# A change to a kernel

A Trainium2 kernel in raw Bass. Each change is traced through the code before it is run; then its result is given, and at the end why.

## The inputs

From the reference program:

~~~python
D_MODEL = 1024
BATCH = 1
SEQ = 256
DEPTH = 1
CHUNK = 64
N_META = 16
POOL_WIDTH = 512
POOL_WINDOWS = (2, 4, 8, 16)
POOL_GROUPS = len(POOL_WINDOWS)
POOL_GROUP_DIM = POOL_WIDTH // POOL_GROUPS
POOL_OUT_DIM = D_MODEL // POOL_GROUPS
CONV_WIDTH = 512
CONV_KERNEL = 31
N_BRANCHES = 2
IN_COLS = POOL_WIDTH + 2 * CONV_WIDTH + N_BRANCHES * D_MODEL
N_EXPERTS = 32
TOP_K = 4
D_EXPERT = D_MODEL
SWIGLU_LIMIT = 7.0
SWIGLU_ALPHA = 1.702
MOE_BLOCK = 256
RMS_EPS = 1e-5
LN_EPS = 1e-5
kernel_name = "hybrid_pool_conformerconv_moe_block"
_drawn_inputs = setup_inputs
def setup_inputs(seed: int = 0) -> dict:
    key = jax.random.key(seed)
    ks = jax.random.split(key, 24)
    f32 = jnp.float32
    n = lambda k, s, sc: jax.random.normal(k, s, f32) * sc
    L_ = DEPTH
    return {
        "x": n(ks[0], (BATCH, SEQ, D_MODEL), 1.0),
        "meta_tokens": n(ks[1], (N_META, D_MODEL), 1.0),
        "norm_mix_g": 1.0 + n(ks[2], (L_, D_MODEL), 0.05),
        "w_in": n(ks[3], (L_, D_MODEL, IN_COLS), D_MODEL ** -0.5),
        "b_in": n(ks[4], (L_, IN_COLS), 0.02),
        "w_pool_grp": n(ks[5], (L_, POOL_GROUPS, POOL_GROUP_DIM, POOL_OUT_DIM), POOL_GROUP_DIM ** -0.5),
        "pool_scale": 1.0 + n(ks[6], (L_, D_MODEL), 0.1),
        "w_dwconv": n(ks[7], (L_, CONV_KERNEL, CONV_WIDTH), CONV_KERNEL ** -0.5),
        "b_dwconv": n(ks[8], (L_, CONV_WIDTH), 0.02),
        "conv_ln_g": 1.0 + n(ks[9], (L_, CONV_WIDTH), 0.05),
        "conv_ln_b": n(ks[10], (L_, CONV_WIDTH), 0.02),
        "w_pw2": n(ks[11], (L_, CONV_WIDTH, D_MODEL), CONV_WIDTH ** -0.5),
        "b_pw2": n(ks[12], (L_, D_MODEL), 0.02),
        "w_out": n(ks[13], (L_, D_MODEL, D_MODEL), D_MODEL ** -0.5),
        "norm_ffn_g": 1.0 + n(ks[14], (L_, D_MODEL), 0.05),
        "router_w": n(ks[15], (L_, D_MODEL, N_EXPERTS), D_MODEL ** -0.5),
        "router_b": n(ks[16], (L_, N_EXPERTS), 0.01),
        "w_gate_up": n(ks[17], (L_, N_EXPERTS, D_MODEL, 2 * D_EXPERT), D_MODEL ** -0.5),
        "b_gate_up": n(ks[18], (L_, N_EXPERTS, 2 * D_EXPERT), 0.02),
        "w_down": n(ks[19], (L_, N_EXPERTS, D_EXPERT, D_MODEL), D_EXPERT ** -0.5),
        "b_down": n(ks[20], (L_, N_EXPERTS, D_MODEL), 0.02),
        "norm_final_g": 1.0 + n(ks[21], (D_MODEL,), 0.05),
    }
def setup_inputs(seed=0):
    import zlib
    import numpy as np
    out = dict(_drawn_inputs(seed))
    spreads = {}
    factors = {'b_gate_up': 5.768, 'b_down': 6.568}
    for name, (base, spread) in spreads.items():
        noise = np.random.default_rng([zlib.crc32(name.encode()), seed]).standard_normal(out[name].shape)
        drawn = base * np.exp(spread * noise) if base else spread * noise
        out[name] = __import__('jax').numpy.asarray(drawn.astype(out[name].dtype))
    for name, factor in factors.items():
        out[name] = (out[name] * factor).astype(out[name].dtype)
    return out
~~~

## The kernel

This version passes the check below. Parts that the changes do not touch are left out, as marked.

~~~python
from contextlib import ExitStack
import concourse.bass as bass
from concourse import mybir
ALU = mybir.AluOpType
ACT = mybir.ActivationFunctionType
F32 = mybir.dt.float32
I32 = mybir.dt.int32
U32 = mybir.dt.uint32
AX_X = mybir.AxisListType.X
P = 128
RMS_EPS = 1e-5
LN_EPS = 1e-5
SWIGLU_LIMIT = 7.0
SWIGLU_ALPHA = 1.702
TOP_K = 4
POOL_WINDOWS = (2, 4, 8, 16)
SLOTS = 64
def block_kernel(nc, x, meta_tokens, norm_mix_g, w_in, b_in, w_pool_grp, pool_scale, w_dwconv, b_dwconv,
                 conv_ln_g, conv_ln_b, w_pw2, b_pw2, w_out, norm_ffn_g, router_w, router_b, w_gate_up,
                 b_gate_up, w_down, b_down, norm_final_g, out):
    SEQ, D = x.shape[1], x.shape[2]
    META = meta_tokens.shape[0]
    L = SEQ + META
    CW = w_dwconv.shape[2]
    TAPS = w_dwconv.shape[1]
    E = router_w.shape[2]
    F = w_down.shape[2]
    KC = D // P
    FC = F // P
    CC = CW // P
    TT = SEQ // P
    PAIRS = E // 2
    PAD = TAPS - 1 - META
    LP = L + PAD
    assert (KC, FC, CC, TT, E) == (8, 8, 4, 2, 32) and PAD >= 0
    with ExitStack() as ctx:
        def sb(name, shape, dt=F32):
            return ctx.enter_context(nc.sbuf_tensor(name, shape, dt))
        def sem(name):
            return ctx.enter_context(nc.semaphore(name))
# ... lines 41 to 43 left out
        hs = sb("hs", [P, TT, D])
        mix = sb("mix", [P, 8, 256])
        work = sb("work", [P, 2, 512])
        sig = sb("sig", [P, 512])
        acts = sb("acts", [P, 2, 512])
        pick = sb("pick", [P, TT, 2 * SLOTS])
        weigh = sb("weigh", [P, TT, 2, 2, SLOTS])
# ... lines 51 to 54 left out
        ident = sb("ident", [P, P])
        iota = sb("iota", [P, 2 * SLOTS])
        ss = sb("ss", [P, 8])
        rstd = sb("rstd", [P, 8])
# ... lines 59 to 66 left out
        most = sb("most", [1, 1])
        flag = sb("flag", [1, 1], I32)
        ps = ctx.enter_context(nc.psum_tensor("ps", [P, 8, 512], F32))
        weighf = weigh[:, :, :, :, :].rearrange("p a b c d -> p (a b c d)")
        ones = weighf[:, 0:P]
        earlier = weighf[:, P:2 * P]
        logits = weighf[:, 256:256 + TT * E].rearrange("p (t e) -> p t e", t=TT)
        expl = weighf[:, 320:320 + TT * E].rearrange("p (t e) -> p t e", t=TT)
        rb = weighf[:, 384:384 + E]
        xg = mix[:, 0:4, :].rearrange("p a b -> p (a b)").rearrange("p (c s) -> p c s", s=2 * SLOTS)
        actT = mix[:, 4:8, :].rearrange("p a b -> p (a b)").rearrange("p (i b s) -> p i b s", i=2, b=FC // 2)
        junk_ffn = work[:, :, :].rearrange("p a b -> p (a b)")
        dnf = dn_ring[:, :, :].rearrange("p a b -> p (a b)")
        cut = [0]
        def take(a, b):
            o = cut[0]
            cut[0] += a * b
            assert cut[0] <= 8 * D
            return dnf[:, o:o + a * b].rearrange("p (a b) -> p a b", b=b)
        xnT = take(KC, L)
        glu = take(CC, LP)
        uT = take(CC, L)
        wpool = take(CC, 256)
        conv = take(CC, SEQ)
        sumA = take(CC, L)
        sq = sumA[:, :, :].rearrange("p a b -> p (a b)")[:, 0:CC * SEQ].rearrange("p (a b) -> p a b", b=SEQ)
        cvsig = uT[:, :, :].rearrange("p a b -> p (a b)")[:, 0:CC * SEQ].rearrange("p (a b) -> p a b", b=SEQ)
        hT = xnT[:, :, 0:SEQ]
        rw = take(KC, E)
        chosen = take(TT * TOP_K, E).rearrange("p (t k) e -> p t k e", t=TT)
        lnr = spread[:, 0, :]
        workf = work[:, :, :].rearrange("p a b -> p (a b)")
        gtsig = workf[:, 0:3 * L].rearrange("p (a b) -> p a b", b=L)
        sumB = workf[:, 0:3 * L].rearrange("p (a b) -> p a b", b=L)
        gasig = acts[:, :, :].rearrange("p a b -> p (a b)").rearrange("p (a b) -> p a b", b=SEQ)
        stage = acts[:, 0, 0:2 * P].rearrange("p (a b) -> p a b", b=P)
        gbsig = hs[:, :, :].rearrange("p a b -> p (a b)").rearrange("p (a b) -> p a b", b=SEQ)
        mixf = mix[:, :, :].rearrange("p a b -> p (a b)")
        meta = mixf[0:META, 0:D]
        junk = mixf[:, D:2 * D]
        rows = {}
        n = 0
# ... lines 109 to 114 left out
        ON_ACT = ("b_in", "g_mix", "b_dw", "ln_g")
        ON_SP = ("ln_b", "b_pw2", "scale", "g_ffn")
        def col(name, m, k=1):
            o = rows[name][0] + m
            return par[:, 0, o:o + k]
        def tap(k, c):
            return par[:, 1, k * CC + c:k * CC + c + 1]
        def wide(ap, k, w):
            return ap.unsqueeze(2).to_broadcast([P, k, w])
        def bank(b, a, w):
            return ps[:, b, 0:a * w].rearrange("p (a w) -> p a w", w=w)
        BLOCKS = [("v", CW, 12), ("gt", 2 * CW, 14), ("u", 0, 0), ("gA", 3 * CW, 2), ("gA", 3 * CW + 512, 4),
                  ("gB", 3 * CW + D, 6), ("gB", 3 * CW + D + 512, 8)]
        def win_block(i):
            s = BLOCKS[i][2]
            return gu_ring[:, s:s + 2, :].rearrange("p a b -> p (a b)").rearrange("p (k n) -> p k n", n=512)
# ... lines 131 to 135 left out
        x_in = [sem(f"x_in{t}") for t in range(TT)]
        meta_in = sem("meta_in")
# ... lines 138 to 150 left out
        scaled = sem("scaled")
# ... lines 152 to 174 left out
        cvsig_ready = sem("cvsig_ready")
        silu_ready = sem("silu_ready")
        pw2_done = sem("pw2_done")
        yb_gated = sem("yb_gated")
        mix_ready = sem("mix_ready")
        wout_done = sem("wout_done")
        hs_turned = sem("hs_turned")
        hT_ready = sem("hT_ready")
        logits_done = sem("logits_done")
        logits_ready = sem("logits_ready")
        top_ready = sem("top_ready")
        topi_ready = sem("topi_ready")
        topf_ready = sem("topf_ready")
        negmax_ready = sem("negmax_ready")
        exp_ready = sem("exp_ready")
        chosen_step = sem("chosen_step")
        esum_ready = sem("esum_ready")
        erec_ready = sem("erec_ready")
        prefix_done = sem("prefix_done")
        place_a = sem("place_a")
        place_ready = sem("place_ready")
        gates_ready = sem("gates_ready")
        most_ready = sem("most_ready")
        flag_ready = sem("flag_ready")
        gu_in = [sem(f"gu_in{j}") for j in range(16)]
        dn_in = [sem(f"dn_in{j}") for j in range(4)]
        bias_in = [sem(f"bias_in{i}") for i in range(2)]
        gu_used = sem("gu_used")
        dn_used = sem("dn_used")
        pick_made = sem("pick_made")
        weigh_made = sem("weigh_made")
# ... lines 206 to 217 left out
        h_added = sem("h_added")
# ... lines 219 to 222 left out
        AHEAD = (11, 9, 7, 5, 3, 1)
        NP = 28
        STEPS = PAIRS + 2 * E
        block = ctx.enter_context(nc.Block())
        @block.sync
        def _(sp):
            for t in range(TT):
                sp.dma_start(h[:, t, :], x[0, t * P:(t + 1) * P, :]).then_inc(x_in[t], 16)
            sp.dma_start(meta, meta_tokens).then_inc(meta_in, 16)
            sp.wait_ge(stage_clear, 1)
            for name in ON_SP:
# ... lines 234 to 237 left out
            def load_block(i, j, part):
                c0 = BLOCKS[i][1]
                w = 512 // part
                for q in range(part):
                    sp.dma_start(win_block(i)[:, :, q * w:(q + 1) * w],
                                 w_in[0, :, c0 + q * w:c0 + (q + 1) * w].rearrange("(k p) n -> p k n", p=P)
                                 ).then_inc(win_in[j + q], 16)
# ... lines 245 to 247 left out
            for i in range(2, 7):
                load_block(i, i + 1, 1)
            sp.dma_start(rw[:, :, :], router_w[0].rearrange("(k p) e -> p k e", p=P)).then_inc(router_in, 16)
            sp.dma_start(rb[:, :], router_b[0].partition_broadcast(P)).then_inc(router_in, 16)
            sp.dma_start(pw2_sb, w_pw2[0].rearrange("(c p) n -> p c n", p=P)).then_inc(pw2_in, 16)
            sp.wait_ge(proj_done, 8)
            sp.dma_start(wout_sb, w_out[0].rearrange("(c p) n -> p c n", p=P)).then_inc(wout_in, 16)
            def load_gu(e, j):
                k = j % KC
                sp.dma_start(gu_ring[:, j, :], w_gate_up[0, e, k * P:(k + 1) * P, :]).then_inc(gu_in[j], 16)
            def load_dn(e, f):
                sp.dma_start(dn_ring[:, f, :].rearrange("p (j n) -> p j n", j=2),
                             w_down[0, e, 2 * f * P:2 * (f + 1) * P, :].rearrange("(j p) n -> p j n", p=P)
                             ).then_inc(dn_in[f], 16)
            def load_bias(e, i):
                sp.dma_start(bias[0:4, i, :], b_gate_up[0, e, :].rearrange("(r c) -> r c", c=512)
                             ).then_inc(bias_in[i], 16)
                sp.dma_start(bias[4:6, i, :], b_down[0, e, :].rearrange("(r c) -> r c", c=512)
                             ).then_inc(bias_in[i], 16)
            load_bias(0, 0)
            load_bias(1, 1)
            for j in range(16):
                if j < 10 and j % 2 == 0:
                    sp.wait_ge(proj_done, 12 + 4 * (j // 2))
                if j == 10:
                    sp.wait_ge(pw2_done, 4)
                if j == 12:
                    sp.wait_ge(wout_done, 4)
                load_gu(j // KC, j)
            sp.wait_ge(logits_done, TT)
            sp.wait_ge(place_ready, 1)
            sp.wait_ge(gates_ready, TT)
            for f in range(4):
                load_dn(0, f)
            def load_gu_of(e, i, n, k):
                sp.wait_ge(gu_used, 16 * (n - 1) + i * KC + k + 1)
                load_gu(e, i * KC + k)
            def load_bias_of(e, i, n):
                sp.wait_ge(dn_used, 8 * (n - 1) + 4 * i + 1)
                load_bias(e, i)
            def load_dn_of(e, i, n):
                for f in range(4):
                    sp.wait_ge(dn_used, 8 * n + 4 * (i - 1) + f + 1)
                    load_dn(e, f)
            def load_step(n, ahead=0):
                for j in range(2 * KC):
                    if j == ahead:
                        load_dn_of(2 * n - 1, 1, n - 1)
                    load_gu_of(2 * n + j // KC, j // KC, n, j % KC)
                    if j == max(KC - 1, ahead - 1):
                        load_bias_of(2 * n, 0, n)
                load_bias_of(2 * n + 1, 1, n)
                load_dn_of(2 * n, 0, n)
# ... lines 301 to 304 left out
            load_dn_of(E - 1, 1, PAIRS - 1)
            sp.wait_ge(flag_ready, 1)
            over = sp.value_load(flag[0:1, 0:1], min_val=0, max_val=1)
            with sp.If(over):
# ... lines 309 to 325 left out
        def _(pool):
            nc.gpsimd.memset(ident[:], 0.0).then_inc(consts_a, 1)
            nc.gpsimd.memset(ones[:], 1.0).then_inc(consts_a, 1)
            nc.gpsimd.memset(seg[:, :, :], 0.0).then_inc(consts_a, 1)
            pool.wait_ge(consts_a, 1)
# ... lines 331 to 333 left out
            nc.gpsimd.affine_select(out=seg[:, :, :], in_=seg[:, :, :], compare_op=ALU.not_equal, fill=1.0, base=0,
                                    pattern=[[-1, 6], [0, SLOTS]], channel_multiplier=1).then_inc(consts_made, 1)
            nc.gpsimd.affine_select(out=earlier[:], in_=ones[:], compare_op=ALU.is_gt, fill=0.0, base=0,
                                    pattern=[[1, P]], channel_multiplier=-1).then_inc(consts_made, 1)
            nc.gpsimd.iota(iota[:], pattern=[[1, 2 * SLOTS]], base=0, channel_multiplier=0,
                           allow_small_or_imprecise_dtypes=True).then_inc(consts_made, 1)
            pool.wait_ge(proj_read, 12)
            pool.wait_ge(glu_ready, 4)
            src, dst = uT, sumA
            for lv in range(4):
# ... lines 344 to 349 left out
                nc.gpsimd.tensor_tensor(dst[:, lv - do:CC - do, lo:L], src[:, lv - so:CC - so, lo:L],
                                        src[:, lv - so:CC - so, lo - w:L - w], ALU.add).then_inc(pool_step, 1)
                src, dst = (sumA, sumB) if lv % 2 == 0 else (sumB, sumA)
            pool.wait_ge(pool_step, 4)
            for g, w in enumerate(POOL_WINDOWS):
                s = (sumA[:, g, META:L] if g % 2 == 0 else sumB[:, g - 1, META:L])
                nc.gpsimd.tensor_scalar(s, s, 1.0 / w, None, ALU.mult).then_inc(pool_step, 1)
            for g in range(CC):
                s = (sumA[:, g, META:L] if g % 2 == 0 else sumB[:, g - 1, META:L])
                pool.wait_ge(pool_step, 5 + g)
                nc.gpsimd.tensor_tensor(uT[:, g, META:L], s, uT[:, g, META:L], ALU.subtract).then_inc(pooled, 1)
            for m in range(KC):
                pool.wait_ge(proj_read, 12 + m + 1)
# ... lines 363 to 366 left out
        def _(act):
# ... lines 368 to 371 left out
            def root(i, k, rows_=P):
                act.wait_ge(meaned, k)
                nc.scalar.activation(ss[0:rows_, i:i + 1], ss[0:rows_, i:i + 1], ACT.Sqrt).then_inc(rooted, 1)
            for i in range(TT + 1):
                root(i, i + 1, P if i < TT else META)
            def evacuate(n, dst, func, name, m, w=SEQ):
                act.wait_ge(proj_done, n + 1)
                nc.scalar.activation(dst, ps[:, n % 4, 0:w], func, bias=col("b_in", m)).then_inc(proj_read, 1)
            act.wait_ge(par_ready, 1)
            for c in range(CC):
# ... lines 382 to 419 left out
            def step(n):
                act.wait_ge(turned, n + 1)
                nc.scalar.activation(spread[:, :, :], bank(6, 2, SEQ), ACT.Copy).then_inc(spread_ready, 1)
                for i in range(2):
                    act.wait_ge(clamped, 4 * n + 2 * i + 1)
                    nc.scalar.activation(sig[:, :], work[:, 0, :], ACT.Sigmoid, scale=SWIGLU_ALPHA
                                         ).then_inc(sig_ready, 1)
                    act.wait_ge(act_turned, 2 * n + i + 1)
                    nc.scalar.activation(actT[:, i, :, :], bank(4 + i, FC // 2, P), ACT.Copy).then_inc(actT_ready, 1)
                for i in range(2):
                    act.wait_ge(dn_used, 8 * n + 4 * (i + 1))
                    nc.scalar.activation(acts[:, i, :], ps[:, 6 + i, :], ACT.Copy).then_inc(y_ready, 1)
            with act.Fori(0, PAIRS) as n:
                step(n)
            act.wait_ge(h_added, 4 * PAIRS + 4)
            act.wait_ge(flag_ready, 1)
            over = act.value_load(flag[0:1, 0:1], min_val=0, max_val=1)
            with act.If(over):
                with act.Fori(PAIRS, STEPS) as n:
                    step(n)
                act.wait_ge(h_added, 4 * STEPS + 4)
            for t in range(TT):
                root(5 + t, 2 * TT + 1 + t + 1)
        @block.vector
        def _(dve):
            nc.vector.memset(stage, 0.0).then_inc(stage_clear, 1)
            nc.vector.memset(glu[:, :, 0:PAD], 0.0).then_inc(pads_made, 1)
            def mean(i, k, src, scratch, rows_=P):
                if k > 1:
                    dve.wait_ge(squared, k - 1)
                nc.vector.scalar_tensor_tensor(scratch, src, 1.0, src, ALU.mult, ALU.mult,
                                               accum_out=ss[0:rows_, i:i + 1]).then_inc(squared, 1)
                dve.wait_ge(squared, k)
                nc.vector.tensor_scalar(ss[0:rows_, i:i + 1], ss[0:rows_, i:i + 1], 1.0 / D, RMS_EPS, ALU.mult,
                                        ALU.add).then_inc(meaned, 1)
            def invert(i, k, rows_=P):
                dve.wait_ge(rooted, k)
                nc.vector.reciprocal(rstd[0:rows_, i:i + 1], ss[0:rows_, i:i + 1]).then_inc(inverted, 1)
                dve.wait_ge(inverted, k)
            for i in range(TT + 1):
                if i < TT:
                    dve.wait_ge(x_in[i], 16)
                    mean(i, i + 1, h[:, i, :], junk)
                else:
                    dve.wait_ge(meta_in, 16)
                    mean(i, i + 1, meta, junk[0:META, :], META)
            dve.wait_ge(par_turned, 1)
            nc.vector.tensor_copy(par[:, :, :], bank(2, 2, P)).then_inc(par_ready, 1)
            dve.wait_ge(par_ready, 1)
            for i in range(TT + 1):
                if i < TT:
                    invert(i, i + 1)
                    nc.vector.tensor_scalar(hs[:, i, :], h[:, i, :], rstd[:, i:i + 1], None, ALU.mult
                                            ).then_inc(scaled, 1)
                else:
                    invert(i, i + 1, META)
                    nc.vector.tensor_scalar(meta, meta, rstd[0:META, i:i + 1], None, ALU.mult).then_inc(scaled, 1)
            for q in range(2 * TT):
                t, hf = q // 2, q % 2
                dve.wait_ge(x_turned, q + 1)
                nc.vector.tensor_tensor(xnT[:, 4 * hf:4 * hf + 4, META + t * P:META + (t + 1) * P], bank(4 + q, 4, P),
                                        wide(col("g_mix", 4 * hf, 4), 4, P), ALU.mult).then_inc(xnT_ready, 1)
            dve.wait_ge(x_turned, 2 * TT + 1)
            nc.vector.tensor_tensor(xnT[:, :, 0:META], bank(0, KC, META), wide(col("g_mix", 0, KC), KC, META),
                                    ALU.mult).then_inc(xnT_ready, 1)
            for c in range(CC):
                dve.wait_ge(proj_read, 4 + c + 1)
                nc.vector.tensor_tensor(glu[:, c, PAD:LP], glu[:, c, PAD:LP], gtsig[:, c % 3, :], ALU.mult
                                        ).then_inc(glu_ready, 1)
            dve.wait_ge(pads_made, 1)
            dve.wait_ge(glu_ready, 4)
            for k in range(TAPS):
                for c in range(CC):
                    if k == 0:
                        ins = nc.vector.tensor_scalar(conv[:, c, :], glu[:, c, 0:SEQ], tap(0, c), col("b_dw", c),
                                                      ALU.mult, ALU.add)
                    else:
# ... lines 497 to 501 left out
            nc.vector.scalar_tensor_tensor(conv, ps[:, 4, 0:SEQ].unsqueeze(1).to_broadcast([P, CC, SEQ]), -1.0 / CW,
                                           conv, ALU.mult, ALU.add).then_inc(centred, 1)
            dve.wait_ge(var_summed, 1)
            nc.vector.tensor_scalar(lnr, ps[:, 5, 0:SEQ], 1.0 / CW, LN_EPS, ALU.mult, ALU.add
# ... lines 506 to 511 left out
            dve.wait_ge(cvsig_ready, 1)
            nc.vector.tensor_tensor(conv, conv, cvsig, ALU.mult).then_inc(silu_ready, 1)
            dve.wait_ge(proj_read, NP)
            dve.wait_ge(ya_gated, KC)
            for q in range(KC // 2):
                dve.wait_ge(pw2_done, q + 1)
                for m in (2 * q, 2 * q + 1):
                    nc.vector.scalar_tensor_tensor(gbsig[:, m, :], ps[:, 4 + q, (m % 2) * SEQ:(m % 2 + 1) * SEQ],
                                                   col("b_pw2", m), gbsig[:, m, :], ALU.add, ALU.mult
                                                   ).then_inc(yb_gated, 1)
                dve.wait_ge(yb_gated, 2 * q + 2)
                nc.vector.tensor_tensor(mix[:, 2 * q:2 * q + 2, :], mix[:, 2 * q:2 * q + 2, :],
                                        gbsig[:, 2 * q:2 * q + 2, :], ALU.add).then_inc(mix_ready, 1)
            def turn_gain(t):
                for hf in range(2):
                    dve.wait_ge(hs_turned, 2 * t + hf + 1)
                    nc.vector.tensor_tensor(hT[:, 4 * hf:4 * hf + 4, t * P:(t + 1) * P], bank(4 + 2 * t + hf, 4, P),
                                            wide(col("g_ffn", 4 * hf, 4), 4, P), ALU.mult).then_inc(hT_ready, 1)
            for t in range(TT):
                for hf in range(2):
                    dve.wait_ge(wout_done, 2 * t + hf + 1)
                    nc.vector.tensor_tensor(h[:, t, hf * 512:(hf + 1) * 512], h[:, t, hf * 512:(hf + 1) * 512],
                                            ps[:, 2 * t + hf, :], ALU.add).then_inc(h_added, 1)
                if t == 0:
                    dve.wait_ge(h_added, 2)
                    mean(3, TT + 2, h[:, 0, :], junk_ffn)
                    invert(3, TT + 2)
                    nc.vector.tensor_scalar(hs[:, 0, :], h[:, 0, :], rstd[:, 3:4], None, ALU.mult).then_inc(scaled, 1)
                    turn_gain(0)
            turn_gain(1)
            dve.wait_ge(h_added, 4)
            mean(4, TT + 3, h[:, 1, :], junk_ffn)
            invert(4, TT + 3)
            nc.vector.tensor_scalar(hs[:, 1, :], h[:, 1, :], rstd[:, 4:5], None, ALU.mult).then_inc(scaled, 1)
            dve.wait_ge(scaled, 2 * TT + 1)
            dve.wait_ge(router_in, 32)
            dve.wait_ge(consts_made, 4)
            for t in range(TT):
                dve.wait_ge(logits_done, t + 1)
                nc.vector.scalar_tensor_tensor(logits[:, t, :], ps[:, t, 0:E], rstd[:, 3 + t:4 + t], rb, ALU.mult,
                                               ALU.add).then_inc(logits_ready, 1)
            for t in range(TT):
                dve.wait_ge(logits_ready, t + 1)
                nc.vector.max(top[:, t, :], logits[:, t, :]).then_inc(top_ready, 1)
            for t in range(TT):
                dve.wait_ge(top_ready, t + 1)
                nc.vector.max_index(topi[:, t, :], top[:, t, :], logits[:, t, :]).then_inc(topi_ready, 1)
                nc.vector.tensor_scalar(negmax[:, t:t + 1], top[:, t, 0:1], -1.0, None, ALU.mult
                                        ).then_inc(negmax_ready, 1)
            for t in range(TT):
                dve.wait_ge(topi_ready, t + 1)
                nc.vector.tensor_copy(topf[:, t, :], topi[:, t, :]).then_inc(topf_ready, 1)
            for k in range(TOP_K):
                for t in range(TT):
                    if k == 0:
                        dve.wait_ge(topf_ready, t + 1)
                        ins = nc.vector.tensor_scalar(chosen[:, t, 0, :], iota[:, 0:E], topf[:, t, 0:1], None,
                                                      ALU.is_equal)
                    else:
                        dve.wait_ge(chosen_step, TT * (k - 1) + t + 1)
                        ins = nc.vector.scalar_tensor_tensor(chosen[:, t, k, :], iota[:, 0:E], topf[:, t, k:k + 1],
                                                             chosen[:, t, k - 1, :], ALU.is_equal, ALU.add)
                    ins.then_inc(chosen_step, 1)
            dve.wait_ge(chosen_step, TT * TOP_K)
            for t in range(TT):
                dve.wait_ge(exp_ready, t + 1)
                nc.vector.scalar_tensor_tensor(expl[:, t, :], expl[:, t, :], 1.0, chosen[:, t, TOP_K - 1, :],
                                               ALU.mult, ALU.mult, accum_out=esum[:, t:t + 1]).then_inc(esum_ready, 1)
            dve.wait_ge(esum_ready, TT)
            nc.vector.reciprocal(erec[:, :], esum[:, :]).then_inc(erec_ready, 1)
            dve.wait_ge(erec_ready, 1)
            for t in range(TT):
                nc.vector.tensor_scalar(gates[:, t, 0:E], expl[:, t, :], erec[:, t:t + 1], None, ALU.mult
                                        ).then_inc(gates_ready, 1)
            dve.wait_ge(prefix_done, 1)
            for t in range(TT):
                nc.vector.scalar_tensor_tensor(place[:, t, 0:E], ps[:, 2, t * E:(t + 1) * E], 1.0,
                                               chosen[:, t, TOP_K - 1, :], ALU.add, ALU.mult).then_inc(place_a, 1)
            nc.vector.reduce_max(most[:, :], ps[0:1, 2, TT * E:(TT + 1) * E], AX_X).then_inc(most_ready, 1)
            dve.wait_ge(place_a, TT)
            nc.vector.tensor_scalar(place[:, :, 0:E], place[:, :, 0:E], -1.0, None, ALU.add).then_inc(place_ready, 1)
            dve.wait_ge(most_ready, 1)
            nc.vector.tensor_scalar(flag[:, :], most[:, :], float(SLOTS), None, ALU.is_gt).then_inc(flag_ready, 1)
            dve.wait_ge(gates_ready, TT)
            dve.wait_ge(place_ready, 1)
            iota_pair = iota[:, 0:SLOTS].unsqueeze(1).unsqueeze(1).to_broadcast([P, TT, 2, SLOTS])
            iota_one = iota[:, :].unsqueeze(1).to_broadcast([P, TT, 2 * SLOTS])
            def select_pair(n, e, first=False):
                if not first:
                    dve.wait_ge(gathered, 2 * n)
                nc.vector.tensor_tensor(pick[:, :, :].rearrange("p t (i s) -> p t i s", i=2), iota_pair,
                                        place[:, :, bass.ds(e, 2)].unsqueeze(3).to_broadcast([P, TT, 2, SLOTS]),
                                        ALU.is_equal).then_inc(pick_made, 1)
                if not first:
                    dve.wait_ge(turned, n)
                dve.wait_ge(pick_made, n + 1)
                for t in range(TT):
                    nc.vector.tensor_tensor(
                        weigh[:, t, :, :, :],
                        pick[:, t, :].rearrange("p (i s) -> p i s", i=2).unsqueeze(2).to_broadcast([P, 2, 2, SLOTS]),
                        gates[:, t, bass.ds(e, 2)].unsqueeze(2).unsqueeze(3).to_broadcast([P, 2, 2, SLOTS]),
                        ALU.mult).then_inc(weigh_made, 1)
            def select_one(n, e):
                dve.wait_ge(gathered, 2 * n)
                nc.vector.tensor_tensor(pick[:, :, :], iota_one,
                                        place[:, :, bass.ds(e, 1)].to_broadcast([P, TT, 2 * SLOTS]),
                                        ALU.is_equal).then_inc(pick_made, 1)
                dve.wait_ge(turned, n)
                dve.wait_ge(pick_made, n + 1)
                for t in range(TT):
                    nc.vector.tensor_tensor(
                        weigh[:, t, :, :, :],
                        pick[:, t, :].rearrange("p (i s) -> p i s", i=2).unsqueeze(2).to_broadcast([P, 2, 2, SLOTS]),
                        gates[:, t, bass.ds(e, 1)].unsqueeze(2).unsqueeze(3).to_broadcast([P, 2, 2, SLOTS]),
                        ALU.mult).then_inc(weigh_made, 1)
            def gather_gain(n):
                for q in range(2):
                    dve.wait_ge(gathered, 2 * n + q + 1)
                    nc.vector.tensor_tensor(xg[:, 4 * q:4 * q + 4, :], bank(4 + q, 4, P),
                                            wide(col("g_ffn", 4 * q, 4), 4, P), ALU.mult).then_inc(xg_ready, 1)
            def swiglu(n, i):
                dve.wait_ge(gu_used, 16 * n + 8 * (i + 1))
                if i:
                    dve.wait_ge(act_ready, 2 * n + i)
                nc.vector.tensor_scalar(work[:, 0, :], ps[:, 2 * i, :], SWIGLU_LIMIT, None, ALU.min
                                        ).then_inc(clamped, 1)
                nc.vector.tensor_scalar(work[:, 1, :], ps[:, 2 * i + 1, :], SWIGLU_LIMIT, -SWIGLU_LIMIT, ALU.min,
                                        ALU.max).then_inc(clamped, 1)
                dve.wait_ge(sig_ready, 2 * n + i + 1)
                nc.vector.tensor_tensor(sig[:, :], work[:, 0, :], sig[:, :], ALU.mult).then_inc(gated, 1)
                dve.wait_ge(gated, 2 * n + i + 1)
                dve.wait_ge(clamped, 4 * n + 2 * i + 2)
                nc.vector.scalar_tensor_tensor(acts[:, i, :], work[:, 1, :], 1.0, sig[:, :], ALU.add, ALU.mult
                                               ).then_inc(act_ready, 1)
            def add_outputs(n):
                for q in range(4):
                    t, hf = q // 2, q % 2
                    dve.wait_ge(scattered, 4 * n + q + 1)
                    if q == 0:
                        dve.wait_ge(h_added, 4 * n + 4)
                    nc.vector.tensor_tensor(h[:, t, hf * 512:(hf + 1) * 512], h[:, t, hf * 512:(hf + 1) * 512],
                                            ps[:, q, :], ALU.add).then_inc(h_added, 1)
            select_pair(0, 0, first=True)
            with dve.Fori(0, PAIRS - 1) as n:
                gather_gain(n)
                swiglu(n, 0)
                select_pair(n + 1, 2 * n + 2)
                swiglu(n, 1)
                add_outputs(n)
            gather_gain(PAIRS - 1)
            swiglu(PAIRS - 1, 0)
            swiglu(PAIRS - 1, 1)
            add_outputs(PAIRS - 1)
            dve.wait_ge(h_added, 4 * PAIRS + 4)
            dve.wait_ge(flag_ready, 1)
            over = dve.value_load(flag[0:1, 0:1], min_val=0, max_val=1)
            with dve.If(over):
                for r in range(2):
                    nc.vector.tensor_scalar(place[:, :, :], place[:, :, :], -float(SLOTS * (r + 1)), None, ALU.add
                                            ).then_inc(place_moved, 1)
                    dve.wait_ge(place_moved, r + 1)
                    with dve.Fori(0, E) as e:
# ... lines 674 to 678 left out
                        add_outputs(n)
                dve.wait_ge(h_added, 4 * STEPS + 4)
            for t in range(TT):
                mean(5 + t, 2 * TT + 1 + t + 1, h[:, t, :], junk2)
# ... lines 683 to 685 left out
                nc.vector.scalar_tensor_tensor(outb[:, t, :], h[:, t, :], rstd[:, 5 + t:6 + t], gfin,
                                               ALU.mult, ALU.mult).then_inc(out_ready, 1)
        @block.tensor
        def _(pe):
# ... lines 690 to 695 left out
            for q in range(2 * TT):
                pe.wait_ge(scaled, q // 2 + 1)
                for i in range(4):
                    c = 4 * (q % 2) + i
                    ins = nc.tensor.transpose(ps[:, 4 + q, i * P:(i + 1) * P], hs[:, q // 2, c * P:(c + 1) * P],
                                              ident[:])
                ins.then_inc(x_turned, 1)
            pe.wait_ge(scaled, TT + 1)
            for c in range(KC):
                ins = nc.tensor.transpose(ps[:, 0, c * META:(c + 1) * META], meta[:, c * P:(c + 1) * P],
# ... lines 706 to 724 left out
            for m in range(KC):
                g = m // 2
                pe.wait_ge(pooled, g + 1)
                mm(ps[:, 4 + m // 2, (m % 2) * SEQ:(m % 2 + 1) * SEQ], wpool[:, g, (m % 2) * P:(m % 2 + 1) * P],
                   uT[:, g, META:L], start=True, stop=True).then_inc(pool_done, 1)
            for n in range(16, 21):
                project(n)
# ... lines 732 to 755 left out
            for t in range(TT):
                for m in range(KC):
                    if t == 0:
                        pe.wait_ge(mix_ready, m // 2 + 1)
                    for hf in range(2):
                        ins = mm(ps[:, 2 * t + hf, :], mix[:, m, t * P:(t + 1) * P],
                                 wout_sb[:, m, hf * 512:(hf + 1) * 512], start=m == 0, stop=m == KC - 1)
                        if m == KC - 1:
                            ins.then_inc(wout_done, 1)
            for q in range(2 * TT):
                pe.wait_ge(h_added, q + 1)
                for i in range(4):
                    c = 4 * (q % 2) + i
                    ins = nc.tensor.transpose(ps[:, 4 + q, i * P:(i + 1) * P], h[:, q // 2, c * P:(c + 1) * P],
                                              ident[:])
                ins.then_inc(hs_turned, 1)
            pe.wait_ge(router_in, 32)
            for t in range(TT):
                pe.wait_ge(hT_ready, 2 * t + 2)
                for k in range(KC):
                    ins = mm(ps[:, t, 0:E], hT[:, k, t * P:(t + 1) * P], rw[:, k, :], start=k == 0, stop=k == KC - 1)
                ins.then_inc(logits_done, 1)
            pe.wait_ge(chosen_step, TT * TOP_K)
            last = [chosen[:, t, TOP_K - 1, :] for t in range(TT)]
            mm(ps[:, 2, 0:E], earlier[:], last[0], start=True, stop=True)
            mm(ps[:, 2, E:2 * E], earlier[:], last[1], start=True, stop=False)
            mm(ps[:, 2, E:2 * E], ones[:], last[0], start=False, stop=True)
            mm(ps[:, 2, 2 * E:3 * E], ones[:], last[0], start=True, stop=False)
            mm(ps[:, 2, 2 * E:3 * E], ones[:], last[1], start=False, stop=True).then_inc(prefix_done, 1)
            def step(n):
                pe.wait_ge(pick_made, n + 1)
                for c in range(KC):
                    for t in range(TT):
                        ins = mm(ps[:, 4 + c // 4, (c % 4) * P:(c % 4 + 1) * P], hs[:, t, c * P:(c + 1) * P],
                                 pick[:, t, :], start=t == 0, stop=t == TT - 1)
                    if c % 4 == 3:
                        ins.then_inc(gathered, 1)
                def turn_weights():
                    pe.wait_ge(weigh_made, 2 * n + 2)
                    for i in range(2):
                        for t in range(TT):
                            ins = nc.tensor.transpose(ps[:, 6, i * SEQ + t * P:i * SEQ + (t + 1) * P],
                                                      weigh[:, t, i, :, :].rearrange("p a b -> p (a b)"), ident[:])
                    ins.then_inc(turned, 1)
                def turn_acts(i):
                    pe.wait_ge(act_ready, 2 * n + i + 1)
                    for b in range(FC // 2):
                        ins = nc.tensor.transpose(ps[:, 4 + i, b * P:(b + 1) * P], acts[:, i, b * P:(b + 1) * P],
                                                  ident[:])
                    ins.then_inc(act_turned, 1)
                def scatter(i):
                    pe.wait_ge(y_ready, 2 * n + i + 1)
                    for t in range(TT):
                        for hf in range(2):
                            ins = mm(ps[:, 2 * t + hf, :], spread[hf * SLOTS:(hf + 1) * SLOTS, i, t * P:(t + 1) * P],
                                     acts[hf * SLOTS:(hf + 1) * SLOTS, i, :], start=i == 0, stop=i == 1)
                            if i == 1:
                                ins.then_inc(scattered, 1)
                pe.wait_ge(h_added, 4 * n + 4)
                for i in range(2):
                    for k in range(KC):
                        if i == 0 and k % 4 == 0:
                            pe.wait_ge(xg_ready, 2 * n + k // 4 + 1)
                        if k == KC - 1:
                            pe.wait_ge(bias_in[i], 32 * n + 32)
                            for g in range(2):
                                for hf in range(2):
                                    mm(ps[hf * SLOTS:(hf + 1) * SLOTS, 2 * i + g, :], seg[:, 2 * g + hf, :],
                                       bias[:, i, :], start=False, stop=False)
                        pe.wait_ge(gu_in[i * KC + k], 16 * n + 16)
                        for g in range(2):
                            for hf in range(2):
                                ins = mm(ps[hf * SLOTS:(hf + 1) * SLOTS, 2 * i + g, :],
                                         xg[:, k, i * SLOTS:(i + 1) * SLOTS],
                                         gu_ring[:, i * KC + k, g * F + hf * 512:g * F + (hf + 1) * 512],
                                         start=k == 0, stop=k == KC - 1)
# ... lines 832 to 857 left out
            with pe.Fori(0, PAIRS) as n:
                step(n)
            pe.wait_ge(flag_ready, 1)
            over = pe.value_load(flag[0:1, 0:1], min_val=0, max_val=1)
            with pe.If(over):
                with pe.Fori(PAIRS, STEPS) as n:
                    step(n)
_INS = ["x", "meta_tokens", "norm_mix_g", "w_in", "b_in", "w_pool_grp", "pool_scale", "w_dwconv", "b_dwconv",
        "conv_ln_g", "conv_ln_b", "w_pw2", "b_pw2", "w_out", "norm_ffn_g", "router_w", "router_b", "w_gate_up",
        "b_gate_up", "w_down", "b_down", "norm_final_g"]
def kernel(**inputs):
# ... lines 869 to 874 left out
    for name in _INS:
        a = _np.ascontiguousarray(inputs[name])
        arrays[f"in_{name}"] = a
        args.append(nc.dram_tensor(f"in_{name}", a.shape, _mybir.dt.from_np(a.dtype), kind="ExternalInput").ap())
    args.append(nc.dram_tensor("out_0", inputs["x"].shape, _mybir.dt.float32, kind="ExternalOutput").ap())
# ... lines 880 to 883 left out
~~~

## The check

Each version is built for the chip and then run in the instruction-level simulator with its race detector on. The run must end, and the outputs must be finite and agree with the reference within bounds. A version can fail by a data race, a semaphore race, a deadlock, NaN or inf, wrong values, a read of memory that it has not written, or a refusal by the build. The simulator fills memory that was never written with NaN and refuses most reads of bytes that still belong to an earlier tile. The race detector takes semaphore waits and drains, with what follows from them, as order. Queue order serves between TensorE's matmuls and transposes, except in the row-tile case below; on another engine it does not order a compute instruction's write after an earlier compute instruction's read, whatever the distance. It also counts as data races, when nothing orders them, two engines on one PSUM bank and 32-partition quadrant, reads included; two matmuls from different row tiles of one tiling mode into one bank and quadrant; and two Pool instructions in which different Q7 cores both read or both write the same 16 partitions, the cores being counted from each operand's start partition. A wait on an engine's compute instruction covers its earlier compute instructions. Most reads of SBUF or PSUM bytes last written under another tensor's name are refused, padding included.

## Change 1, to the kernel above

~~~diff
--- before.py
+++ after.py
@@ -94,6 +94,7 @@
         hT = xnT[:, :, 0:SEQ]
         rw = take(KC, E)
         chosen = take(TT * TOP_K, E).rearrange("p (t k) e -> p t k e", t=TT)
+        lgT = sig[:, 0:SEQ]
         lnr = spread[:, 0, :]
         workf = work[:, :, :].rearrange("p a b -> p (a b)")
         gtsig = workf[:, 0:3 * L].rearrange("p (a b) -> p a b", b=L)
@@ -181,6 +182,9 @@
         hs_turned = sem("hs_turned")
         hT_ready = sem("hT_ready")
         logits_done = sem("logits_done")
+        groups_ready = sem("groups_ready")
+        logits_turned = sem("logits_turned")
+        logits_summed = sem("logits_summed")
         logits_ready = sem("logits_ready")
         top_ready = sem("top_ready")
         topi_ready = sem("topi_ready")
@@ -191,6 +195,7 @@
         esum_ready = sem("esum_ready")
         erec_ready = sem("erec_ready")
         prefix_done = sem("prefix_done")
+        counts_done = sem("counts_done")
         place_a = sem("place_a")
         place_ready = sem("place_ready")
         gates_ready = sem("gates_ready")
@@ -274,9 +279,10 @@
                 if j == 12:
                     sp.wait_ge(wout_done, 4)
                 load_gu(j // KC, j)
-            sp.wait_ge(logits_done, TT)
+            sp.wait_ge(logits_done, 1)
             sp.wait_ge(place_ready, 1)
             sp.wait_ge(gates_ready, TT)
+            sp.wait_ge(counts_done, 1)
             for f in range(4):
                 load_dn(0, f)
             def load_gu_of(e, i, n, k):
@@ -456,24 +462,20 @@
                 dve.wait_ge(rooted, k)
                 nc.vector.reciprocal(rstd[0:rows_, i:i + 1], ss[0:rows_, i:i + 1]).then_inc(inverted, 1)
                 dve.wait_ge(inverted, k)
-            for i in range(TT + 1):
-                if i < TT:
-                    dve.wait_ge(x_in[i], 16)
-                    mean(i, i + 1, h[:, i, :], junk)
-                else:
-                    dve.wait_ge(meta_in, 16)
-                    mean(i, i + 1, meta, junk[0:META, :], META)
+            tiles = [(P, h[:, t, :], hs[:, t, :], x_in[t]) for t in range(TT)] + [(META, meta, meta, meta_in)]
+            def norm_in(i):
+                n, src, dst, _ = tiles[i]
+                invert(i, i + 1, n)
+                nc.vector.tensor_scalar(dst, src, rstd[0:n, i:i + 1], None, ALU.mult).then_inc(scaled, 1)
+            for i, (n, src, _, loaded) in enumerate(tiles):
+                dve.wait_ge(loaded, 16)
+                mean(i, i + 1, src, junk[0:n, :], n)
+                if i:
+                    norm_in(i - 1)
+            norm_in(TT)
             dve.wait_ge(par_turned, 1)
             nc.vector.tensor_copy(par[:, :, :], bank(2, 2, P)).then_inc(par_ready, 1)
             dve.wait_ge(par_ready, 1)
-            for i in range(TT + 1):
-                if i < TT:
-                    invert(i, i + 1)
-                    nc.vector.tensor_scalar(hs[:, i, :], h[:, i, :], rstd[:, i:i + 1], None, ALU.mult
-                                            ).then_inc(scaled, 1)
-                else:
-                    invert(i, i + 1, META)
-                    nc.vector.tensor_scalar(meta, meta, rstd[0:META, i:i + 1], None, ALU.mult).then_inc(scaled, 1)
             for q in range(2 * TT):
                 t, hf = q // 2, q % 2
                 dve.wait_ge(x_turned, q + 1)
@@ -527,28 +529,34 @@
                     dve.wait_ge(hs_turned, 2 * t + hf + 1)
                     nc.vector.tensor_tensor(hT[:, 4 * hf:4 * hf + 4, t * P:(t + 1) * P], bank(4 + 2 * t + hf, 4, P),
                                             wide(col("g_ffn", 4 * hf, 4), 4, P), ALU.mult).then_inc(hT_ready, 1)
+            def norm_ffn(t):
+                dve.wait_ge(h_added, 2 * t + 2)
+                mean(3 + t, TT + 2 + t, h[:, t, :], junk_ffn)
+                invert(3 + t, TT + 2 + t)
+            def scale_ffn(t):
+                nc.vector.tensor_scalar(hs[:, t, :], h[:, t, :], rstd[:, 3 + t:4 + t], None, ALU.mult
+                                        ).then_inc(scaled, 1)
             for t in range(TT):
                 for hf in range(2):
                     dve.wait_ge(wout_done, 2 * t + hf + 1)
                     nc.vector.tensor_tensor(h[:, t, hf * 512:(hf + 1) * 512], h[:, t, hf * 512:(hf + 1) * 512],
                                             ps[:, 2 * t + hf, :], ALU.add).then_inc(h_added, 1)
                 if t == 0:
-                    dve.wait_ge(h_added, 2)
-                    mean(3, TT + 2, h[:, 0, :], junk_ffn)
-                    invert(3, TT + 2)
-                    nc.vector.tensor_scalar(hs[:, 0, :], h[:, 0, :], rstd[:, 3:4], None, ALU.mult).then_inc(scaled, 1)
+                    norm_ffn(0)
+                    scale_ffn(0)
                     turn_gain(0)
             turn_gain(1)
-            dve.wait_ge(h_added, 4)
-            mean(4, TT + 3, h[:, 1, :], junk_ffn)
-            invert(4, TT + 3)
-            nc.vector.tensor_scalar(hs[:, 1, :], h[:, 1, :], rstd[:, 4:5], None, ALU.mult).then_inc(scaled, 1)
-            dve.wait_ge(scaled, 2 * TT + 1)
+            norm_ffn(1)
+            dve.wait_ge(logits_done, 1)
+            nc.vector.tensor_copy(lgT, ps[:, 0, 0:SEQ]).then_inc(groups_ready, 1)
+            dve.wait_ge(logits_turned, 1)
+            nc.vector.tensor_reduce(logits, ps[:, 1, 0:TT * P].rearrange("p (t g e) -> p t e g", t=TT, g=4), AX_X,
+                                    ALU.add).then_inc(logits_summed, 1)
+            dve.wait_ge(logits_summed, 1)
             dve.wait_ge(router_in, 32)
             dve.wait_ge(consts_made, 4)
             for t in range(TT):
-                dve.wait_ge(logits_done, t + 1)
-                nc.vector.scalar_tensor_tensor(logits[:, t, :], ps[:, t, 0:E], rstd[:, 3 + t:4 + t], rb, ALU.mult,
+                nc.vector.scalar_tensor_tensor(logits[:, t, :], logits[:, t, :], rstd[:, 3 + t:4 + t], rb, ALU.mult,
                                                ALU.add).then_inc(logits_ready, 1)
             for t in range(TT):
                 dve.wait_ge(logits_ready, t + 1)
@@ -583,17 +591,16 @@
             for t in range(TT):
                 nc.vector.tensor_scalar(gates[:, t, 0:E], expl[:, t, :], erec[:, t:t + 1], None, ALU.mult
                                         ).then_inc(gates_ready, 1)
+            scale_ffn(1)
             dve.wait_ge(prefix_done, 1)
             for t in range(TT):
                 nc.vector.scalar_tensor_tensor(place[:, t, 0:E], ps[:, 2, t * E:(t + 1) * E], 1.0,
                                                chosen[:, t, TOP_K - 1, :], ALU.add, ALU.mult).then_inc(place_a, 1)
-            nc.vector.reduce_max(most[:, :], ps[0:1, 2, TT * E:(TT + 1) * E], AX_X).then_inc(most_ready, 1)
             dve.wait_ge(place_a, TT)
             nc.vector.tensor_scalar(place[:, :, 0:E], place[:, :, 0:E], -1.0, None, ALU.add).then_inc(place_ready, 1)
-            dve.wait_ge(most_ready, 1)
-            nc.vector.tensor_scalar(flag[:, :], most[:, :], float(SLOTS), None, ALU.is_gt).then_inc(flag_ready, 1)
             dve.wait_ge(gates_ready, TT)
             dve.wait_ge(place_ready, 1)
+            dve.wait_ge(scaled, 2 * TT + 1)
             iota_pair = iota[:, 0:SLOTS].unsqueeze(1).unsqueeze(1).to_broadcast([P, TT, 2, SLOTS])
             iota_one = iota[:, :].unsqueeze(1).to_broadcast([P, TT, 2 * SLOTS])
             def select_pair(n, e, first=False):
@@ -602,7 +609,9 @@
                 nc.vector.tensor_tensor(pick[:, :, :].rearrange("p t (i s) -> p t i s", i=2), iota_pair,
                                         place[:, :, bass.ds(e, 2)].unsqueeze(3).to_broadcast([P, TT, 2, SLOTS]),
                                         ALU.is_equal).then_inc(pick_made, 1)
-                if not first:
+                if first:
+                    dve.wait_ge(counts_done, 1)
+                else:
                     dve.wait_ge(turned, n)
                 dve.wait_ge(pick_made, n + 1)
                 for t in range(TT):
@@ -652,6 +661,10 @@
                     nc.vector.tensor_tensor(h[:, t, hf * 512:(hf + 1) * 512], h[:, t, hf * 512:(hf + 1) * 512],
                                             ps[:, q, :], ALU.add).then_inc(h_added, 1)
             select_pair(0, 0, first=True)
+            dve.wait_ge(counts_done, 1)
+            nc.vector.reduce_max(most[:, :], ps[0:1, 3, 0:E], AX_X).then_inc(most_ready, 1)
+            dve.wait_ge(most_ready, 1)
+            nc.vector.tensor_scalar(flag[:, :], most[:, :], float(SLOTS), None, ALU.is_gt).then_inc(flag_ready, 1)
             with dve.Fori(0, PAIRS - 1) as n:
                 gather_gain(n)
                 swiglu(n, 0)
@@ -770,18 +783,23 @@
                                               ident[:])
                 ins.then_inc(hs_turned, 1)
             pe.wait_ge(router_in, 32)
-            for t in range(TT):
-                pe.wait_ge(hT_ready, 2 * t + 2)
-                for k in range(KC):
-                    ins = mm(ps[:, t, 0:E], hT[:, k, t * P:(t + 1) * P], rw[:, k, :], start=k == 0, stop=k == KC - 1)
-                ins.then_inc(logits_done, 1)
+            pe.wait_ge(hT_ready, 2 * TT)
+            for k in range(KC):
+                g = k % 4
+                ins = mm(ps[g * E:(g + 1) * E, 0, 0:SEQ], rw[:, k, :], hT[:, k, :], start=k < 4, stop=k >= 4)
+            ins.then_inc(logits_done, 1)
+            pe.wait_ge(groups_ready, 1)
+            for t in range(TT):
+                ins = nc.tensor.transpose(ps[:, 1, t * P:(t + 1) * P], lgT[:, t * P:(t + 1) * P], ident[:])
+            ins.then_inc(logits_turned, 1)
             pe.wait_ge(chosen_step, TT * TOP_K)
-            last = [chosen[:, t, TOP_K - 1, :] for t in range(TT)]
-            mm(ps[:, 2, 0:E], earlier[:], last[0], start=True, stop=True)
-            mm(ps[:, 2, E:2 * E], earlier[:], last[1], start=True, stop=False)
-            mm(ps[:, 2, E:2 * E], ones[:], last[0], start=False, stop=True)
-            mm(ps[:, 2, 2 * E:3 * E], ones[:], last[0], start=True, stop=False)
-            mm(ps[:, 2, 2 * E:3 * E], ones[:], last[1], start=False, stop=True).then_inc(prefix_done, 1)
+            last = chosen[:, :, TOP_K - 1, :]
+            mm(ps[:, 2, 0:TT * E], earlier, last, start=True, stop=True)
+            mm(ps[:, 2, E:TT * E], ones, last[:, 0, :], start=False, stop=True, skip_group_check=True
+               ).then_inc(prefix_done, 1)
+            for t in range(TT):
+                ins = mm(ps[:, 3, 0:E], ones, last[:, t, :], start=t == 0, stop=t == TT - 1)
+            ins.then_inc(counts_done, 1)
             def step(n):
                 pe.wait_ge(pick_made, n + 1)
                 for c in range(KC):
@@ -812,6 +830,7 @@
                             if i == 1:
                                 ins.then_inc(scattered, 1)
                 pe.wait_ge(h_added, 4 * n + 4)
+                pe.wait_ge(most_ready, 1)
                 for i in range(2):
                     for k in range(KC):
                         if i == 0 and k % 4 == 0:
~~~

### Trace

1. Hunks in order.
- `lgT = sig[:, 0:SEQ]`: a [128, 256] view of `sig`.
- New semaphores `groups_ready`, `logits_turned`, `logits_summed` and `counts_done`.
- SP waits `logits_done` 1 instead of 2, plus `counts_done` 1, before `load_dn(0, f)`.
- DVE start: means and scalings interleaved, and the `par` copy moved after them.
- DVE ffn norm: `norm_ffn`/`scale_ffn`; `scale_ffn(1)` now follows the gates.
- DVE logits: bank 0 copied to `lgT`, then bank 1 reduced into `logits`.
- `reduce_max` and the flag move behind `select_pair(0, 0, first=True)`, reading bank 3.
- PE: router logits in four column tiles of bank 0, two transposes into bank 1, a merged prefix in bank 2, counts in bank 3, and a `most_ready` wait in `step`.

2. Start-up order on DVE. The trips are mean(0); mean(1), norm_in(0); mean(2), norm_in(1); norm_in(2). Does any wait outrun its producer? `norm_in(0)` waits `rooted` 1, and ACT's `root(0, 1)` waits `meaned` 1, already queued. For mean(2), `squared` 2 was raised by mean(1). Last, `norm_in(2)` waits `rooted` 3, from `meaned` 3. ACT's printed `act.wait_ge(par_ready, 1)` stands after its three roots, so delaying the `par` copy makes no cycle there. ACT lines 368 to 371 are left out.

3. Bytes in that stretch. `meta` is scaled in place; mean(2) read it, and inside mean `dve.wait_ge(squared, 3)` orders that read before the write. `junk` lies in `mixf[:, D:2D]`, beside `meta`. Its rewrites follow `squared` waits. `rstd` is read after `inverted`. `scaled` still counts 1, 2, 3 for tiles 0, 1 and meta, which fits PE's `q // 2 + 1` and `TT + 1`.

4. Could PE overwrite banks 2 and 3 before the later `par` copy reads them? The x transposes use banks 4 to 7 and the meta transposes bank 0. DVE copies `par`, waits `par_ready`, and only then makes `xnT`, which projections need. The body of `project` is left out; the printed part does not bring it forward.

5. FFN norm. `norm_ffn(0)` gives mean(3, 4) after `h_added` 2, and `norm_ffn(1)` gives mean(4, 5) after `h_added` 4. Same indices as before. `hs[:, 1, :]` is written later by `scale_ffn(1)`. Its old contents are `gbsig`, last read by the `mix_ready` adds. PE waited on `mix_ready` before `wout_done`, which DVE waited on, so write after read is ordered. The counter reaches 3 + 1 + 1 = 5 = `2 * TT + 1`, and that wait precedes the first `pick_made`, so PE's gather sees the scaled rows.

6. Logit matmuls. k = 0 writes partitions 0:32 of bank 0, start; k = 3 writes 96:128, start; k = 4 returns to 0:32 without start; k = 7 ends 96:128. Does one start clear another group's bits? The Trainium skill's PSUM page makes the zero region bank × written quadrants, and each group owns one quadrant exactly. Partition 96 is a permitted column tile. K is 128 for all, so there is only one row tile. The operands `rw[:, k, :]` [128, 32] and `hT[:, k, :]` [128, 256] give [32, 256]. Bank 0 was last read by DVE's first `h_added`; PE waited `h_added` 4 and `hT_ready` 4.

7. One increment, `logits_done` 1, sits on k = 7. TensorE matmuls complete in program order, so it covers all eight. The printed waiters, SP and DVE, both ask for 1. Lines 382 to 419 are left out, so another waiter cannot be excluded or assumed.

8. `lgT`. DVE writes all 128 partitions × 256 columns before PE reads them, through `groups_ready`, all under the tensor `sig`. ACT's next printed write of `sig` waits `clamped` 1, which DVE raises only after passing `logits_turned`, so the transposes have read it. Earlier use of `sig` in left-out ACT lines is not visible.

9. Transposes: `lgT[:, t*128:(t+1)*128]` lands in bank 1 as tokens × (g e). Bank 1 was freed by `h_added` 2. The view `"p (t g e) -> p t e g"` has steps 128, 1, 32 and counts 2, 32, 4. Reducing X sums the four k-groups, each holding k and k + 4, into [128, 2, 32]. One PSUM input and three free dims are fine for this VectorE reduce. The logits equal the previous sum up to fp32 rounding.

10. The in-place logits step reads `logits` after `logits_summed` 1. `rb`, columns 384:416, does not overlap 256:320. `router_in` and `consts_made` waits remain. ALU order of the reduce's positional arguments is the builder's matter.

11. Prefix. `last` is [128, 2, 32] with steps 128 and 1, 64 moving columns, against output columns 0:64. The first matmul starts and sets the bits on 0:64. The second adds `ones` × last[0] onto 32:64 without start. Thus token tile 1 gets earlier·last1 + ones·last0, exactly the old value. Column counts agree; `mm` itself is in left-out lines.

12. Counts. Bank 3, columns 0:32, start at t = 0, add at t = 1. Bank 3's last reader was `h_added` 4, waited for. While PE writes bank 3, DVE reads bank 2 for `place`: different banks.

13. Is `ones`/`earlier` overwritten while PE still reads? `select_pair(0, 0, first=True)` writes all 512 columns of `weigh`. Before it stands `dve.wait_ge(counts_done, 1)`, raised by the last matmul using them. Other regions: `logits` reads are behind `topi_ready` and `exp_ready`, `rb` behind `logits_ready`, and `expl` behind `gates_ready`. Pool's read of `ones` is behind `consts_made` 4.

14. SP's `load_dn(0, f)` overwrites `chosen`, `rw` and `hT` in `dn_ring`. PE's last `chosen` read is counts, covered by the new wait; DVE's last is the `place_a` pair, covered by `place_ready`.

15. Moved maximum. PE step 0 gathers into banks 4 and 5 while DVE reads bank 3. The gate/up matmuls reach bank 3 at i = 1, g = 1; before them is `pe.wait_ge(most_ready, 1)`. Cycle? DVE needs only `counts_done`, issued before step 0, to raise `most_ready`. Trips 7 and 15 find the value already 1. `place`'s reads of bank 2 precede `pick_made`, so they are covered too. Part of `step` is left out, after these printed waits.

16. Flag: `reduce_max` reads 32 identical-row counts from partition 0. `flag_ready` is raised before the DVE loop; SP, ACT, PE and DVE wait for it only later. Four more semaphores and no new memory.

17. Weighing: no printed line yields a race, cycle or wrong value. The riskiest new access is the bank 3 read beside PE's step 0, closed by `pe.wait_ge(most_ready, 1)`; next is `weigh` over `ones`, closed by `counts_done`. What remains is builder acceptance of the 3-D moving operand and the keyword on `mm`, and hidden uses of `sig`. The forecast is a pass.

Verdict before the run: it passes the check (chance of passing: 83 in 100).

### Result

The version passed the check.

## Why change 1 passed

A near version failed with a data race:

~~~text
RaceCondition: Single-core race (core 0)
WRITE(weigh) without proper synchronization with prior op READ(weigh) which is PE instruction #360, but this WRITE is only synchronized with PE instructions through #358.
Prior Instruction I-2337 :  PE Matmult out=[dt.float32@ps_set+1536:[[4096, 128], [1, 32]]] in=[dt.float32@dn_ring_set+8024:[[8192, 128], [1, 32]], dt.float32@weigh_set:[[512, 128], [1, 128]]] start_tensor_calc=False stop_tensor_calc=True tile_size=(128, 128) tile_position=(0, 0)  update:S[counts_done]++1
[cut]
~~~

From that version to this one:

~~~diff
--- before.py
+++ after.py
@@ -283,4 +283,5 @@
             sp.wait_ge(place_ready, 1)
             sp.wait_ge(gates_ready, TT)
+            sp.wait_ge(counts_done, 1)
             for f in range(4):
                 load_dn(0, f)
@@ -545,6 +546,6 @@
                     scale_ffn(0)
                     turn_gain(0)
+            turn_gain(1)
             norm_ffn(1)
-            turn_gain(1)
             dve.wait_ge(logits_done, 1)
             nc.vector.tensor_copy(lgT, ps[:, 0, 0:SEQ]).then_inc(groups_ready, 1)
@@ -580,5 +581,4 @@
                                                              chosen[:, t, k - 1, :], ALU.is_equal, ALU.add)
                     ins.then_inc(chosen_step, 1)
-            scale_ffn(1)
             dve.wait_ge(chosen_step, TT * TOP_K)
             for t in range(TT):
@@ -592,4 +592,5 @@
                 nc.vector.tensor_scalar(gates[:, t, 0:E], expl[:, t, :], erec[:, t:t + 1], None, ALU.mult
                                         ).then_inc(gates_ready, 1)
+            scale_ffn(1)
             dve.wait_ge(prefix_done, 1)
             for t in range(TT):
@@ -609,5 +610,7 @@
                                         place[:, :, bass.ds(e, 2)].unsqueeze(3).to_broadcast([P, TT, 2, SLOTS]),
                                         ALU.is_equal).then_inc(pick_made, 1)
-                if not first:
+                if first:
+                    dve.wait_ge(counts_done, 1)
+                else:
                     dve.wait_ge(turned, n)
                 dve.wait_ge(pick_made, n + 1)
~~~

The weakest place is the reuse of `weigh`. `ones` and `earlier` are views of it (`weighf[:, 0:P]`, `weighf[:, P:2 * P]`), and the first `select_pair` overwrites them all.

In the kernel before the change, the count matmuls carried `prefix_done` themselves, so DVE's `dve.wait_ge(prefix_done, 1)` covered every read of `ones`. The change raises `prefix_done` before two further matmuls into bank 3. In `select_pair(0, 0, first=True)`, the branch `if first: dve.wait_ge(counts_done, 1)` restores the order.

The near version lacked that branch. Its message names PE #360, a read of `weigh_set` at offset 0, written to `ps_set+1536` (1536 / 512 = bank 3) and updating `counts_done`. DVE was ordered only through #358. Counting back over the two count matmuls, #358 is the one that raises `prefix_done`.

The message's other input, `dn_ring_set+8024`, is `chosen`. SP's added `sp.wait_ge(counts_done, 1)` guards it against `load_dn`. Without it, `place_ready` and `gates_ready` imply only the prefix matmuls, so a second race there is likely. The printed message does not name it, and that wait alone was not run.

The deciding rule is the check's: semaphore waits make order, and here a wait reaches only the signalling instruction and earlier ones. The message confirms it.

On a chip. No chip run of this version is shown, and a pass in the simulator leaves that open.

The trace in hindsight. The forecast was right. Step 13 decided it: `weigh` over `ones` is held by `counts_done`, the pair the near version's message names. Step 14 found the matching guard on `chosen`, and step 15 the bank 3 order through `most_ready`. One detail is false: step 4 speaks of banks 2 and 3, but `bank(2, 2, P)` is `ps[:, 2, 0:256]`, so the `par` copy reads bank 2 alone; the step's conclusion does not change.

The pass settles the doubts left in step 17: the builder took the 3-D moving operand and the keyword on `mm`, and no hidden use of `sig` collided. It also settles the reduce's argument order from step 10. Steps 2, 4, 7, 8, 11 and 15 touched left-out lines (ACT, `project`, `mm`, `step`) and said so. Step 17 ranked the bank 3 read above `weigh`; the run shows only that the `weigh` guard is necessary, while dropping the `most_ready` wait was not run.

To carry over. When a change splits one completion semaphore into two so that a consumer can start earlier, list every buffer the later instructions still read, aliases included, and check that each overwriter, on every engine and DMA queue, is ordered after those instructions, by a wait on the later semaphore or by what follows from other waits and drains.
